# A change to a kernel

A Trainium2 kernel in Tile. Each change is traced through the code before it is run; then its result is given, and at the end why.

## The inputs

From the reference program:

~~~python
D_MODEL = 2048
BATCH = 1
SEQ = 256
DEPTH = 1
NSA_HEADS = 8
NSA_KV_GROUPS = 2
NSA_HEAD_DIM = 128
CMP_LEN = 32
CMP_STRIDE = 16
SLC_BLOCK = 64
SLC_TOPK = 8
WINDOW = 512
WIN_QBLOCK = 128
SLC_QBLOCK = 64
SSD_INNER = D_MODEL
SSD_HEAD_DIM = 64
SSD_HEADS = SSD_INNER // SSD_HEAD_DIM
SSD_GROUPS = 4
SSD_STATE = 128
SSD_CONV = 4
SSD_CHUNK = 128
RET_HEADS = 4
RET_QK_DIM = 128
RET_V_DIM = 256
RET_CHUNK = 128
D_FF = -(-8 * D_MODEL // (3 * 256)) * 256
NSA_Q = NSA_HEADS * NSA_HEAD_DIM
NSA_KV = NSA_KV_GROUPS * NSA_HEAD_DIM
SSD_BC = SSD_GROUPS * SSD_STATE
SSD_CONV_DIM = SSD_INNER + 2 * SSD_BC
RET_QK = RET_HEADS * RET_QK_DIM
RET_V = RET_HEADS * RET_V_DIM
IN_SPLITS = (NSA_Q, 6 * NSA_KV, 3 * NSA_HEADS, SSD_INNER, SSD_CONV_DIM, SSD_HEADS, 2 * RET_QK, RET_V, RET_V, 3 * D_MODEL)
D_IN = sum(IN_SPLITS)
NEG_INF = -1e30
FORCE_SCORE = 1e9
EPS = 1e-6
kernel_name = 'hybrid_nsa_ssd_retention_block'
_first_inputs = setup_inputs
_narrow_inputs = setup_inputs
~~~

The reference program's inputs, by name, type and shape:

~~~text
x: float32 [1, 256, 2048]
norm_mix: float32 [1, 2048]
w_in: float32 [1, 2048, 16952]
cmp_k_pe: float32 [1, 32, 128]
cmp_k_w1: float32 [1, 4096, 128]
cmp_k_w2: float32 [1, 128, 128]
cmp_v_pe: float32 [1, 32, 128]
cmp_v_w1: float32 [1, 4096, 128]
cmp_v_w2: float32 [1, 128, 128]
conv_w: float32 [1, 4, 3072]
conv_b: float32 [1, 3072]
dt_bias: float32 [1, 32]
a_log: float32 [1, 32]
d_skip: float32 [1, 32]
ssd_norm: float32 [1, 2048]
ret_norm: float32 [1, 4, 256]
p_nsa: float32 [1, 1024, 2048]
p_ssd: float32 [1, 2048, 2048]
p_ret: float32 [1, 1024, 2048]
w_out: float32 [1, 2048, 2048]
norm_ffn: float32 [1, 2048]
w_gate: float32 [1, 2048, 5632]
w_up: float32 [1, 2048, 5632]
w_down: float32 [1, 5632, 2048]
norm_final: float32 [2048]
~~~

## The kernel

This version passes the check below. Parts that the changes do not touch are left out, as marked.

~~~python
import math
from collections import deque
from contextlib import ExitStack
import numpy as np
import concourse.bass as bass
import concourse.tile as tile
from concourse import mybir
F32 = mybir.dt.float32
F32R = mybir.dt.float32r
AF = mybir.ActivationFunctionType
OP = mybir.AluOpType
AX = mybir.AxisListType
PSUM = bass.MemoryType.PSUM
DRAM = bass.MemoryType.DRAM
P = 128
D = 2048
S = 256
NT = 2
KD = D // P
D_FF = 5632
KF = D_FF // P
EPS = 1e-6
NEG = -1e32
O_Q, O_KV, O_Z, O_X, O_B, O_C = 0, 1024, 2584, 4632, 6680, 7192
O_RQ, O_RV, O_RG, O_MG = 7736, 8760, 9784, 10808
NSA_SLOPES = [2.0 ** -(i + 1) for i in range(8)]
NCMP = 15
NC2 = 32
CMP_LEN, CMP_STRIDE = 32, 16
def _constants():
# ... lines 31 to 38 left out
    diff = (i[:, None] - i[None, :]).astype(np.float64)
# ... lines 40 to 57 left out
    for names in ([n for n in parts if n not in late + nsa], late, nsa):
        o = 0
        for n in names:
            off[n] = (o, o + parts[n].shape[1])
            o += parts[n].shape[1]
        packed.append(np.ascontiguousarray(np.concatenate([parts[n] for n in names], axis=1)))
    return (*packed, off)
_CST, _CSTR, _CSTN, _COFF = _constants()
_POFF = {}
def _params(i):
    def cols(a, n):
        return np.asarray(a).reshape(n, P).T
    parts = {
        "nmix": cols(i["norm_mix"], 16),
# ... lines 72 to 77 left out
        "vpe": np.asarray(i["cmp_v_pe"])[0].T,
        "dtb": np.broadcast_to(np.asarray(i["dt_bias"]), (P, 32)),
        "alog": np.broadcast_to(np.asarray(i["a_log"]), (P, 32)),
        "dskip": np.broadcast_to(np.asarray(i["d_skip"]), (P, 32)),
    }
    o = 0
    for n, a in parts.items():
        _POFF[n] = (o, o + a.shape[1])
        o += a.shape[1]
    return np.ascontiguousarray(np.concatenate(list(parts.values()), axis=1))
def _build(tc, a):
    nc = tc.nc
    ctx = ExitStack()
    w_in = a["w_in"]
    def pool(name, bufs=1, side=None, space=None, waits="tile"):
        kw = {}
        if space is not None:
            kw["space"] = space
        if side is not None:
            kw["side"] = side
        if space is not DRAM:
            kw["reuse_waits"] = waits
        es = ExitStack()
        p = es.enter_context(tc.tile_pool(name=name, bufs=bufs, **kw))
        return p, es
    cp, _c = pool("const", side="right")
    ctx.enter_context(_c)
    rawp, _c = pool("raw", 4, side="right")
    ctx.enter_context(_c)
    hlp, _c = pool("hl", 4)
    ctx.enter_context(_c)
    ap_, _c = pool("acts")
    ctx.enter_context(_c)
    mp, _c = pool("main", 4, space=PSUM)
    ctx.enter_context(_c)
    xp, _c = pool("aux", 4, space=PSUM)
    ctx.enter_context(_c)
    dp, _c = pool("bounce", 1, space=DRAM)
    ctx.enter_context(_c)
    def act(out, in_, func, **kw):
        nc.scalar.activation(out, in_, func, **kw)
    V = nc.vector
    def aux(name="ax"):
        return xp.tile([P, 512], F32, tag="ax", name=name)
    cst = cp.tile([P, _CST.shape[1]], F32, name="cst")
    prm = cp.tile([P, a["prm"].shape[1]], F32, name="prm")
    with tc.high_priority(offset=100000):
        nc.scalar.dma_start(prm, a["prm"])
    def C(n, of=None):
        lo, hi = _COFF[n]
        return (cst if of is None else of)[:, lo:hi]
    def R(n):
        lo, hi = _POFF[n]
        return prm[:, lo:hi]
    ident = C("ident")
    tri = C("tri")
    mhalf = cp.tile([P, 8], F32, name="mhalf")
    nc.gpsimd.memset(mhalf, -0.5)
    hconv = cp.tile([P, 120], F32, name="hconv")
    def transpose(out, in_):
        n = in_.shape[0]
        nc.tensor.transpose(out, in_, ident[:n, :n])
    def rsqrt(out, in_, scale, eps):
        n = out.shape[1]
        nc.gpsimd.tensor_scalar(out, in_, scale, eps, OP.mult, OP.add)
        nc.gpsimd.tensor_tensor(out, out, mhalf[:, :n], OP.pow)
    urgent, steady, slow = deque(), deque(), deque()
    def pump():
        for q in (urgent, steady, slow):
            if q:
                try:
                    next(q[0])
                except StopIteration:
                    q.popleft()
                return
    def drain(*queues):
        for q in queues:
            while q:
                for _ in q.popleft():
                    pass
    def pause(n):
        for _ in range(n):
            yield
    def stream(xh, xl, K, w, c0, n, evac, tail=0, before=None, fine=False):
        ps = [mp.tile([P, 512], F32, tag="mp", name=f"mp{t}") for t in range(NT)]
        cnt = 0
        held = []
        for kq in range(0, K, 2):
            if before is not None:
                before(kq)
            parts = lambda kq: [slice(0, 1), slice(1, 2)] if fine and kq == 0 else [slice(0, 2)]
            raw = rawp.tile([P, 2, 512], F32, tag="raw", name="raw")
            src = w[kq * P:(kq + 2) * P, c0:c0 + n].rearrange("(k p) c -> p k c", p=P)
            wh = hlp.tile([P, 2, 512], F32R, tag="wh", name="wh")
            wl = hlp.tile([P, 2, 512], F32R, tag="wl", name="wl")
            with tc.high_priority(offset=3000):
                for ks in parts(kq):
                    nc.sync.dma_start(raw[:, ks, :n], src[:, ks, :])
                    act(wh[:, ks, :n], raw[:, ks, :n], AF.Copy)
                    V.tensor_tensor(wl[:, ks, :n], raw[:, ks, :n], wh[:, ks, :n], OP.subtract)
            if kq == K - 4:
                drain(urgent)
            held += [(kq + kk, kk, t, wh, wl) for kk in range(2) for t in range(NT)]
            if kq >= K - 2 * tail and kq < K - 2:
                continue
            if tail and kq == K - 2:
                held.sort(key=lambda e: (e[2], e[0]))
            for k, kk, t, h, l in held:
                ts = slice(t * P, (t + 1) * P)
                o = ps[t][:, :n]
                for i, (xx, ww) in enumerate(((xh, h), (xh, l), (xl, h))):
                    mm = nc.tensor.matmul(o, xx[:, k, ts], ww[:, kk, :n], start=(k == 0 and i == 0),
                                          stop=(k == K - 1 and i == 2))
                    if tail and k >= K - 2 * tail:
                        tc.keep_in_program_order(mm)
                    cnt += 1
                    if cnt % 3 == 0:
                        pump()
                if tail and k == K - 1 and t < NT - 1:
                    evac(t, ps[t][:, :n])
            held = []
        drain(urgent, steady)
        for t in range(NT - 1 if tail else 0, NT):
            evac(t, ps[t][:, :n])
    def to_features(src, c0, scale, s0, dh, dl, k0):
        for b in range(0, 4, 2):
            ps = aux("tf")
            for bb in range(2):
                for t in range(NT):
                    transpose(ps[:, bb * S + t * P: bb * S + (t + 1) * P],
                              src[:, t, c0 + (b + bb) * P: c0 + (b + bb + 1) * P])
                    yield
            for bb in range(2):
                k = k0 + b + bb
                pv = ps[:, bb * S:(bb + 1) * S]
                sv = scale[:, s0 + b + bb: s0 + b + bb + 1]
                act(dh[:, k, :], pv, AF.Copy, scale=sv)
                V.scalar_tensor_tensor(dl[:, k, :], pv, sv, dh[:, k, :], OP.mult, OP.subtract)
    def exchange(pl, src, queue, tag="tq", bufs=1):
        tq = pl.tile([P, 4, 8, 32], F32, tag=tag, name="tq", bufs=bufs)
        st = pl.tile([P, 4, 8, 32], F32, tag="xs", name="st_x", bufs=1)
        for t in range(NT):
            V.transpose(tq.rearrange("p b (f t) q -> p t f b q", t=NT)[:, t], src[:, t, :].rearrange("p (f b q) -> p f b q", f=4, b=4))
        for x in range(4):
            for b in range(4):
                queue.dma_start(st[32 * b:32 * b + 32, x], tq[32 * x:32 * x + 32, b])
        return st
    def quarters(d, k, n):
        return d[:, k:k + n, :].rearrange("p f (t a q) -> p a (f t) q", t=NT, a=4)
    def task_exchange(pl, src, dh, dl, k0, scale=None, gap=24, **kw):
        st = exchange(pl, src, nc.gpsimd, **kw)
        yield from pause(gap)
        oh, ol = quarters(dh, k0, 4), quarters(dl, k0, 4)
        if scale is not None:
            for f in range(4):
                v = st.rearrange("p a (f t) q -> p f a (t q)", f=4)[:, f]
                V.tensor_scalar(v, v, scale[:, f:f + 1], None, OP.mult)
        act(oh, st, AF.Copy)
        V.tensor_tensor(ol, st, oh, OP.subtract)
    uh = ap_.tile([P, KD, S], F32R, tag="ah", name="uh")
    ul = ap_.tile([P, KD, S], F32R, tag="al", name="ul")
    xt_pool, xt_es = pool("xt", side="right")
    xT = xt_pool.tile([P, KD, S], F32, name="xT")
    xsq = xt_pool.tile([P, 2, S], F32, name="xsq")
    xTr = a["xT"].rearrange("(k p) t -> p k t", p=P)
    ones = cp.tile([P, 1], F32, name="ones")
    nc.gpsimd.memset(ones, 1.0)
    idle = xt_pool.tile([P, 384], F32, name="idle")
    V.memset(idle, 0.0)
    warm = cp.tile([P, 1], F32, name="warm")
    def load_x(k, queue):
        queue.dma_start(xT[:, k, :], xTr[:, k, :])
    def use_x(k):
        sv = R("nmix")[:, k:k + 1]
        act(uh[:, k, :], xT[:, k, :], AF.Copy, scale=sv)
        V.scalar_tensor_tensor(ul[:, k, :], xT[:, k, :], sv, uh[:, k, :], OP.mult, OP.subtract)
    def square_x(k):
        if k < 2:
            act(xsq[:, k, :], xT[:, k, :], AF.Square)
        else:
            act(xT[:, k, :], xT[:, k, :], AF.Square)
            V.tensor_tensor(xsq[:, k % 2, :], xsq[:, k % 2, :], xT[:, k, :], OP.add)
    rstd = cp.tile([P, 2], F32, name="rstd")
    hrstd = cp.tile([P, 2], F32, name="hrstd")
    def row_norm(ps):
        for t in range(NT):
            for i in range(2):
                nc.tensor.matmul(ps[:, t:t + 1], xsq[:, i, t * P:(t + 1) * P], ones, start=(i == 0), stop=(i == 1))
        ssq = cp.tile([P, 2], F32, name="ssq")
        V.tensor_copy(ssq, ps[:, 0:2])
        rsqrt(rstd, ssq, 1.0 / D, EPS)
        V.tensor_scalar(hrstd, rstd, 0.5, None, OP.mult)
        V.tensor_scalar(hconv[:, 0:96], R("convw"), 0.5, None, OP.mult)
        V.tensor_scalar(hconv[:, 96:120], R("convb"), 0.5, None, OP.mult)
    def proj(c0, n, evac, **kw):
        stream(uh, ul, KD, w_in, c0, n, evac, **kw)
    nyp, ny_es = pool("nsay")
    cbst = [nyp.tile([P, CMP_LEN // 2, P], F32R, tag=f"yn{i}", name=f"cbst{i}") for i in range(2)]
    bp, b_es = pool("bigT")
    ysh = bp.tile([P, KD, S], F32R, tag="bh", name="ysh")
    ysl = bp.tile([P, KD, S], F32R, tag="bl", name="ysl")
    np1, np1_es = pool("nsa1")
    def evac_to(get, scale=None):
        box = []
        def f(t, ps):
            if not box:
                box.append(get())
            n = ps.shape[1]
            act(box[0][:, t, :n], ps, AF.Copy, scale=(rstd if scale is None else scale)[:, t:t + 1])
        f.box = box
        return f
    def conv_pair(src, c0, ch, dst):
        ps = aux("cv")
        for b in range(2):
            for t in range(NT):
                transpose(ps[:, b * S + t * P: b * S + (t + 1) * P],
                          src[:, t, c0 + b * P: c0 + (b + 1) * P])
                yield
        for b in range(2):
            c = ch + b
            pv = ps[:, b * S:(b + 1) * S]
            d = dst[:, b, :]
            act(d, pv, AF.Identity, scale=hconv[:, 72 + c:73 + c], bias=hconv[:, 96 + c:97 + c])
            for j in range(1, 4):
                wj = hconv[:, (3 - j) * 24 + c:(3 - j) * 24 + c + 1]
                V.scalar_tensor_tensor(d[:, j:], pv[:, :S - j], wj, d[:, j:], OP.mult, OP.add)
        th = sp_.tile([P, 2, S], F32, tag="th", name="th", bufs=2)
        act(th, dst, AF.Tanh)
        V.scalar_tensor_tensor(dst, th, 1.0, dst, OP.add, OP.mult)
    HN = 1056
    hpieces = ((0, 512), (512, 256), (768, 288))
    hps = [[(mp if c == 0 else xp).tile([P, 512], F32, tag="mp" if c == 0 else "ax", name="hp") for _ in range(NT)]
           for c in range(3)]
    with tc.high_priority(offset=90000):
        load_x(0, nc.sync)
        act(warm, ones, AF.Tanh)
        use_x(0)
        pre = hps[2][1]
        for i in range(4):
            nc.tensor.matmul(pre[:, 0:256], idle[:, 0:P], idle[:, P:384], start=True, stop=True)
    for k in range(KD):
        raw = xt_pool.tile([P, HN], F32, tag="hraw", name="hraw", bufs=5)
        wh = xt_pool.tile([P, HN], F32R, tag="hwh", name="hwh", bufs=3)
        wl = xt_pool.tile([P, HN], F32R, tag="hwl", name="hwl", bufs=3)
        with tc.high_priority(offset=3000):
            if k == 0:
                for c0, n in hpieces[:1] + ((512, 544),):
                    nc.sync.dma_start(raw[:, c0:c0 + n], w_in[0:P, O_B + c0:O_B + c0 + n])
                load_x(1, nc.sync)
            else:
                nc.sync.dma_start(raw, w_in[k * P:(k + 1) * P, O_B:O_B + HN])
                if k + 1 < KD:
                    load_x(k + 1, nc.sync)
            if k > 0:
                use_x(k)
            for c0, n in (hpieces[:1] + ((512, 544),) if k < 2 else ((0, HN),)):
                act(wh[:, c0:c0 + n], raw[:, c0:c0 + n], AF.Copy)
                V.tensor_tensor(wl[:, c0:c0 + n], raw[:, c0:c0 + n], wh[:, c0:c0 + n], OP.subtract)
        if k >= 2:
            square_x(k - 2)
        for c, (c0, n) in enumerate(hpieces):
            for t in range(NT):
                ts = slice(t * P, (t + 1) * P)
                for i, (xx, ww) in enumerate(((uh, wh), (uh, wl), (ul, wh))):
                    nc.tensor.matmul(hps[c][t][:, 0:n], xx[:, k, ts], ww[:, c0:c0 + n],
                                     start=(k == 0 and i == 0), stop=(k == KD - 1 and i == 2))
    nc.sync.dma_start(cst, a["cst"])
    for k in (KD - 2, KD - 1):
        square_x(k)
# ... lines 347 to 349 left out
    bt = sp_.tile([P, NT, 512], F32, tag="t4a", name="bt")
    ct = sp_.tile([P, NT, 544], F32, tag="t4b", name="ct")
# ... lines 352 to 354 left out
        c0, n = hpieces[c]
        for t in range(NT):
            act(ct[:, t, c0 - 512:c0 - 512 + n], hps[c][t][:, 0:n], AF.Copy, scale=rstd[:, t:t + 1])
    bc = sp_.tile([P, 8, S], F32, name="bc")
    btok = sp_.tile([P, 4, P], F32, name="btok")
    sm = sp_.tile([P, 10, 64], F32, name="sm")
    def task_b():
        yield from pause(4)
        for c in range(0, 4, 2):
            yield from conv_pair(bt, c * P, 16 + c, bc[:, c:c + 2, :])
        yield from pause(10)
        ps = aux("bk")
        for g in range(4):
            transpose(ps[:, g * P:(g + 1) * P], bc[:, g, 0:P])
            yield
        act(btok, ps.rearrange("p (g n) -> p g n", g=4), AF.Copy)
    steady.append(task_b())
    steady.append(conv_pair(ct, 0, 20, bc[:, 4:6, :]))
    def s64(i):
        return sm[:, i, :]
    def s3(i):
        return sm[:, i, :].rearrange("p (t h) -> p t h", t=NT)
# ... lines 377 to 379 left out
    adram = dp.tile([32, NT, P], F32, name="adram")
    def task_dt():
# ... lines 382 to 397 left out
        ps = aux("acum")
# ... lines 399 to 404 left out
        act_t = sp_.tile([32, NT, P], F32, name="act_t")
# ... lines 406 to 410 left out
    def h8(v):
        return v.rearrange("p (h q) -> p h q", h=8)
    def b64(v):
        return v.unsqueeze(2).broadcast_to([P, 8, 64])
    erows, ys, zs = {}, {}, {}
    def task_decay(g):
        hs = slice(8 * g, 8 * g + 8)
        erow = erows[g] = sp_.tile([P, 8, NT, P], F32, tag="e8", name="erow", bufs=2)
# ... lines 419 to 421 left out
        ps = aux("cb")
# ... lines 423 to 426 left out
        cbm = sp_.tile([P, NT, P], F32, tag="cbm", name="cbm")
# ... lines 428 to 446 left out
    def task_x(g, xg):
        hs = slice(8 * g, 8 * g + 8)
        erow = erows[g]
        xc = sp_.tile([P, 4, S], F32, tag="xc", name="xc")
# ... lines 451 to 453 left out
        xdt = sp_.tile([P, NT, 512], F32, tag="xdt", name="xdt")
        y = ys[g] = sp_.tile([P, NT, 512], F32, tag="y", name="y")
        xw = sp_.tile([P, 512], F32, tag="xw", name="xw")
# ... lines 457 to 466 left out
        ps = aux("st")
        nc.tensor.matmul(ps, btok[:, g, :], xw, start=True, stop=True)
        yield
        prev = sp_.tile([P, 512], F32, tag="prev", name="prev")
# ... lines 471 to 478 left out
        ps = aux("yo")
        nc.tensor.matmul(ps, bc[:, 4 + g, P:S], prev, start=True, stop=True)
        yield
        yo = sp_.tile([P, 512], F32, tag="prev", name="yo")
        V.tensor_tensor(h8(yo), h8(ps), b64(eac[:, hs]), OP.mult)
        V.tensor_tensor(y[:, 1, :], y[:, 1, :], yo, OP.add)
    def task_z(g, zg):
        y = ys[g]
        sq = sp_.tile([P, 4], F32, tag="sq", name="sq")
        for t in range(NT):
            th = sp_.tile([P, 512], F32, tag="th", name="thz", bufs=2)
# ... lines 490 to 497 left out
    for g in range(4):
        steady.append(task_decay(g))
        ev = evac_to(lambda: sp_.tile([P, NT, 512], F32, tag="t4a", name="xg"))
        proj(O_X + 512 * g, 512, ev)
        steady.append(task_x(g, ev.box[0]))
        ev = evac_to(lambda: sp_.tile([P, NT, 512], F32, tag="t4b", name="zg"), hrstd)
        proj(O_Z + 512 * g, 512, ev)
        steady.append(task_z(g, ev.box[0]))
    n4 = lambda nm: (lambda: np1.tile([P, NT, 512], F32, tag="n4", name=nm, bufs=2))
# ... lines 507 to 511 left out
    merged = mpool.tile([P, NT, D], F32, name="merged")
    gp, g_es = pool("mgate", side="right")
    np2, np2_es = pool("nsa2", side="right")
    NK = 2 * S + 16
    kTh = np2.tile([P, 2, NK], F32R, name="kTh")
    kTl = np2.tile([P, 2, NK], F32R, name="kTl")
    vth = np2.tile([P, NT, 2, S], F32R, name="vth")
    vtl = np2.tile([P, NT, 2, S], F32R, name="vtl")
    gates = np2.tile([P, NT, 24], F32, name="gates")
    blk = {}
    for b in range(2):
        blk[b] = np2.tile([P, CMP_LEN, NC2], F32, tag="bp", name=f"blk{b}", bufs=2)
    vch = np2.tile([P, 2, P], F32R, name="vch")
    vcl = np2.tile([P, 2, P], F32R, name="vcl")
    cstn = np2.tile([P, _CSTN.shape[1]], F32, name="cstn")
    nc.gpsimd.dma_start(cstn, a["cstn"])
    pcz = np2.tile([P, 4, P], F32, name="pcz")
    cscr = np2.tile([P, 2, NK], F32, tag="w1", name="cscr", bufs=2).rearrange("p a b -> p (a b)")
    hs, w2, uz = (cscr[:, i * S:(i + 1) * S].rearrange("p (b e) -> p b e", b=2) for i in range(3))
    u = cscr[:, 3 * S:4 * S].rearrange("p (i n) -> p i n", i=4)
    fold = cscr[:, 4 * S:4 * S + NC2]
    def split(dh, dl, src):
        act(dh, src, AF.Copy)
        V.tensor_tensor(dl, src, dh, OP.subtract)
    def mm3(out, lh, ll, rh, rl, start=True, stop=True):
        nc.tensor.matmul(out, lh, rh, start=start, stop=False)
        yield
        nc.tensor.matmul(out, lh, rl, start=False, stop=False)
        yield
        nc.tensor.matmul(out, ll, rh, start=False, stop=stop)
        yield
# ... lines 543 to 567 left out
    def task_compress():
# ... lines 569 to 571 left out
        ps = aux("c1")
        for q in range(8):
            raw = rawp.tile([P, 4, 2, P], F32, tag="raw", name="craw")
            wh = hlp.tile([P, 4, 2 * P], F32R, tag="wh", name="cwh")
            wl = hlp.tile([P, 4, 2 * P], F32R, tag="wl", name="cwl")
# ... lines 577 to 606 left out
        ps = aux("c2")
# ... lines 608 to 616 left out
        ps = aux("kt")
# ... lines 618 to 629 left out
    box = {}
    def evac_v(t, b, ps):
        act(vth[:, t, b, :], ps, AF.Copy, scale=rstd[:, t:t + 1])
        V.scalar_tensor_tensor(vtl[:, t, b, :], ps, rstd[:, t:t + 1], vth[:, t, b, :], OP.mult, OP.subtract)
    def evac_ks(t, ps):
        if t == 0:
            box["ks"] = n4("ks")()
        act(box["ks"][:, t, 0:S], ps[:, 0:S], AF.Copy, scale=rstd[:, t:t + 1])
        evac_v(t, 0, ps[:, S:2 * S])
# ... lines 639 to 644 left out
    def evac_vw(t, ps):
        evac_v(t, 1, ps[:, 0:S])
        act(gates[:, t, :], ps[:, S:S + 24], AF.Tanh, scale=hrstd[:, t:t + 1])
        V.tensor_scalar(gates[:, t, :], gates[:, t, :], 1.0, 0.5, OP.add, OP.mult)
    proj(O_KV + 1280, 280, evac_vw)
    qT = {}
    def task_q(g, q):
        qT[g] = [np2.tile([P, 4, S], F32R, tag=n, name=n) for n in ("qTh", "qTl")]
# ... lines 653 to 664 left out
    def task_attend(g, t):
        nk = (t + 1) * P
        qs = slice(t * P, (t + 1) * P)
        gt = gates[:, t, 12 * g:12 * g + 12].rearrange("p (j b) -> p j b", j=4)
        st = np2.tile([P, 4, 12], F32, tag="st", name="st", bufs=2)
# ... lines 670 to 673 left out
        for j in range(4):
            h = 4 * g + j
            if j % 2 == 0:
                pt = np2.tile([P, 2, NK], F32, tag="w1", name="pt", bufs=2)
# ... lines 678 to 684 left out
        def wide(i, j=None):
            v = pts[i]
            ap = [list(v.ap[0]), [NK, 2], [nk + 16, 2], [1, nk]]
            w = bass.AP(tensor=v.tensor, offset=v.offset, ap=ap)
            return w if j is None else w[:, j]
# ... lines 690 to 709 left out
        ps = aux("pcT")
# ... lines 711 to 713 left out
        pT = np2.tile([P, 2, 512], F32R, tag="bp", name="pcT", bufs=2)
        split(pT[:, 0, :], pT[:, 1, :], ps)
        todo = [(vch[:, g, :], vcl[:, g, :], pT[:, 0, :], pT[:, 1, :])]
        for b in range(2):
            for kb in range(t + 1):
# ... lines 719 to 723 left out
                pT = np2.tile([P, 2, 512], F32R, tag="bp", name="pT", bufs=2)
# ... lines 725 to 732 left out
    def nsa_queries(g):
        ev = evac_to(n4("q"))
        proj(O_Q + 512 * g, 512, ev)
        steady.append(task_q(g, ev.box[0]))
        for t in range(NT):
            slow.append(task_attend(g, t))
    ynh = nyp.tile([P, 8, S], F32R, tag="yn0", name="ynh")
    ynl = nyp.tile([P, 8, S], F32R, tag="yn1", name="ynl")
    nsa_queries(0)
    def merge(b, yh, yl, K, w, after=None, chunks=range(4)):
        for c in chunks:
            cs = slice(c * 512, (c + 1) * 512)
            box = []
            def ev_gate(t, ps):
                if not box:
                    box.append(gp.tile([P, NT, 512], F32, tag="gt", name="gt"))
                act(box[0][:, t, :], ps, AF.Tanh, scale=hrstd[:, t:t + 1])
            proj(O_MG + b * D + c * 512, 512, ev_gate)
            gt = box[0]
            def ev_p(t, ps):
                if b == 1:
                    V.scalar_tensor_tensor(merged[:, t, cs], gt[:, t, :], 1.0, ps, OP.add, OP.mult)
                else:
                    V.scalar_tensor_tensor(gt[:, t, :], gt[:, t, :], 1.0, ps, OP.add, OP.mult)
                    nc.gpsimd.tensor_tensor(merged[:, t, cs], merged[:, t, cs], gt[:, t, :], OP.add)
            stream(yh, yl, K, w, c * 512, 512, ev_p)
            if after is not None:
                after(c)
    merge(1, ysh, ysl, KD, a["p_ssd"], chunks=(0,))
    drain(slow)
    nsa_queries(1)
    merge(1, ysh, ysl, KD, a["p_ssd"], chunks=(1, 2, 3))
    drain(slow)
    np2_es.close()
    np1_es.close()
    b_es.close()
    ryp, ry_es = pool("rety")
    yrh = ryp.tile([P, 8, S], F32R, name="yrh")
    yrl = ryp.tile([P, 8, S], F32R, name="yrl")
    rp, r_es = pool("ret")
    cstr = rp.tile([P, _CSTR.shape[1]], F32, name="cstr")
    nc.gpsimd.dma_start(cstr, a["cstr"])
    rqT = rp.tile([P, 4, S], F32, name="rqT")
    rkT = rp.tile([P, 4, S], F32, name="rkT")
    qdT = rp.tile([P, 4, P], F32, name="qdT")
    kd = rp.tile([P, 4, P], F32, name="kd")
    rv = rp.tile([P, NT, 1024], F32, name="rv")
    rg = rp.tile([P, NT, 1024], F32, name="rg")
    yy = rp.tile([P, NT, 1024], F32, name="yy")
    rq = rp.tile([P, NT, 512], F32, tag="r4", name="rq", bufs=2)
    rk = rp.tile([P, NT, 512], F32, tag="r4", name="rk", bufs=2)
    def task_rt(src, dst):
        yield from pause(3)
        for hp in range(2):
# ... lines 787 to 792 left out
            pv = ps.rearrange("p (j l) -> p j l", j=2)
            act(dst[:, 2 * hp:2 * hp + 2, :], pv, AF.Copy)
            if src is rq:
                V.tensor_tensor(qdT[:, 2 * hp:2 * hp + 2, :], pv[:, :, P:S],
                                C("qdec", cstr).rearrange("p (h l) -> p h l", h=4)[:, 2 * hp:2 * hp + 2, :], OP.mult)
        if src is rk:
            V.tensor_tensor(kd, rk[:, 0, :].rearrange("p (h d) -> p h d", h=4),
                            C("kdec", cstr).unsqueeze(2).broadcast_to([P, 4, P]), OP.mult)
    def task_ret(heads):
        yield from pause(3)
        for h in heads:
            vs = slice(h * 256, (h + 1) * 256)
            ps = aux("rs")
            for t in range(NT):
                ts = slice(t * P, (t + 1) * P)
                nc.tensor.matmul(ps[:, ts], rkT[:, h, ts], rqT[:, h, ts], start=True, stop=True)
                yield
            sT = rp.tile([P, NT, P], F32, tag="sT", name="sT", bufs=2)
            V.tensor_tensor(sT, ps[:, 0:S].rearrange("p (t l) -> p t l", t=NT),
                            C("dmat", cstr)[:, h * P:(h + 1) * P].unsqueeze(1).broadcast_to([P, NT, P]), OP.mult)
            ps = aux("rp")
            nc.tensor.matmul(ps[:, 0:256], kd[:, h, :], rv[:, 0, vs], start=True, stop=True)
            yield
            rprev = rp.tile([P, 256], F32, tag="rprev", name="rprev", bufs=2)
            act(rprev, ps[:, 0:256], AF.Copy)
            yield from pause(4)
            ps = aux("ry")
            nc.tensor.matmul(ps[:, 0:256], sT[:, 0, :], rv[:, 0, vs], start=True, stop=True)
            yield
            nc.tensor.matmul(ps[:, 256:512], sT[:, 1, :], rv[:, 1, vs], start=True, stop=False)
            yield
            nc.tensor.matmul(ps[:, 256:512], qdT[:, h, :], rprev, start=False, stop=True)
            yield
            bn = rp.tile([P, NT, 10], F32, tag="bn", name="bn", bufs=2)
            for t in range(NT):
                V.bn_stats(bn[:, t, 0:6], ps[:, t * 256:(t + 1) * 256])
                V.bn_aggr(bn[:, t, 6:8], bn[:, t, 0:6])
                rsqrt(bn[:, t, 8:9], bn[:, t, 7:8], 1.0, EPS)
                V.tensor_scalar(yy[:, t, vs], ps[:, t * 256:(t + 1) * 256], bn[:, t, 6:7], bn[:, t, 8:9],
                                OP.subtract, OP.mult)
    def task_rg(c):
        cs = slice(c * 512, (c + 1) * 512)
        for t in range(NT):
            th = rp.tile([P, 512], F32, tag="rth", name="rth", bufs=2)
            act(th, rg[:, t, cs], AF.Tanh)
            V.scalar_tensor_tensor(rg[:, t, cs], th, 1.0, rg[:, t, cs], OP.add, OP.mult)
            V.tensor_tensor(yy[:, t, cs], yy[:, t, cs], rg[:, t, cs], OP.mult)
        yield from task_exchange(rp, yy[:, :, cs], yrh, yrl, 4 * c, R("retn")[:, 4 * c:4 * c + 4])
    proj(O_RQ, 512, evac_to(lambda: rq))
    steady.append(task_rt(rq, rqT))
    proj(O_RQ + 512, 512, evac_to(lambda: rk))
    steady.append(task_rt(rk, rkT))
    for c in range(2):
        proj(O_RV + 512 * c, 512, evac_to(lambda: rv[:, :, c * 512:(c + 1) * 512]))
        steady.append(task_ret((2 * c, 2 * c + 1)))
    for c in range(2):
        proj(O_RG + 512 * c, 512, evac_to(lambda: rg[:, :, c * 512:(c + 1) * 512], hrstd))
        steady.append(task_rg(c))
    merge(0, ynh, ynl, 8, a["p_nsa"])
    r_es.close()
    mtp, mt_es = pool("mT")
    mh = mtp.tile([P, KD, S], F32R, name="mh")
    ml = mtp.tile([P, KD, S], F32R, name="ml")
    def task_merged(c):
        if c < 3:
            yield from pause(2)
            yield from task_exchange(mtp, merged[:, :, c * 512:(c + 1) * 512], mh, ml, c * 4)
            return
        yield from pause(6)
        for t in range(NT):
# ... lines 863 to 866 left out
            pv = ps.rearrange("p (b q) -> p b q", b=4)
            o = (slice(None), slice(4 * c, 4 * c + 4), slice(t * P, (t + 1) * P))
            act(mh[o], pv, AF.Copy)
            V.tensor_tensor(ml[o], pv, mh[o], OP.subtract)
    merge(2, yrh, yrl, 8, a["p_ret"],
          after=lambda c: urgent.append(task_merged(c)))
    fh = ap_.tile([P, KD, S], F32R, tag="ah", name="fh")
    fl = ap_.tile([P, KD, S], F32R, tag="al", name="fl")
    sq2 = cp.tile([P, NT, 4], F32, name="sq2")
    r2 = cp.tile([P, 3, NT], F32, name="r2")
    xres = a["x"].rearrange("(t p) c -> p t c", p=P)
    box = {}
    def open_x2():
        g_es.close()
        m_es.close()
        x2p, box["x2es"] = pool("x2", side="right")
        box["x2"] = x2p.tile([P, NT, D], F32, name="x2")
        for c in range(4):
            nc.gpsimd.dma_start(box["x2"][:, :, c * 512:(c + 1) * 512], xres[:, :, c * 512:(c + 1) * 512])
        box["tmp"], box["tmpes"] = pool("ftmp", side="right")
    def task_f(c):
        if c < 3:
            yield from pause(2)
            yield from task_exchange(box["tmp"], box["x2"][:, :, c * 512:(c + 1) * 512], fh, fl, c * 4,
                                     R("nffn")[:, 4 * c:4 * c + 4], tag="hb", bufs=2)
        else:
            yield from pause(4)
            yield from to_features(box["x2"], c * 512, R("nffn"), c * 4, fh, fl, c * 4)
    for c in range(4):
        cs = slice(c * 512, (c + 1) * 512)
        def ev_o(t, ps):
            if c == 0 and t == 0:
                open_x2()
            x2 = box["x2"]
            V.scalar_tensor_tensor(x2[:, t, cs], ps, 0.5, x2[:, t, cs], OP.mult, OP.add)
            jk = box["tmp"].tile([P, 512], F32, tag="jk", name="jk", bufs=2)
            act(jk, x2[:, t, cs], AF.Square, accum_out=sq2[:, t, c:c + 1])
        stream(mh, ml, KD, a["w_out"], c * 512, 512, ev_o)
        urgent.append(task_f(c))
    x2, tmp_p, x2_es, tmp_es = box["x2"], box["tmp"], box["x2es"], box["tmpes"]
    V.tensor_reduce(r2[:, 0, :], sq2, AX.X, OP.add)
    rsqrt(r2[:, 0, :], r2[:, 0, :], 1.0 / D, EPS)
    V.tensor_scalar(r2[:, 1, :], r2[:, 0, :], 0.5, None, OP.mult)
    V.tensor_tensor(r2[:, 2, :], r2[:, 0, :], r2[:, 1, :], OP.mult)
    mt_es.close()
    ry_es.close()
    ny_es.close()
    hp_, h_es = pool("hT")
    hh = hp_.tile([P, KF, S], F32R, name="hh")
    hl = hp_.tile([P, KF, S], F32R, name="hl")
    def task_hidden(hb, i):
        yield from pause(2)
        yield from task_exchange(tmp_p, hb, hh, hl, 4 * i, tag="hb", bufs=2)
    for i in range(11):
        hbox = []
        def ev_g(t, ps):
            if not hbox:
                hbox.append(tmp_p.tile([P, NT, 512], F32, tag="hb", name="hb", bufs=2))
            th = tmp_p.tile([P, 512], F32, tag="jk", name="fth", bufs=2)
            act(th, ps, AF.Tanh, scale=r2[:, 1, t:t + 1])
            V.scalar_tensor_tensor(hbox[0][:, t, :], th, 1.0, ps, OP.add, OP.mult)
        stream(fh, fl, KD, a["w_gate"], i * 512, 512, ev_g)
        hb = hbox[0]
        def ev_u(t, ps):
            V.scalar_tensor_tensor(hb[:, t, :], hb[:, t, :], r2[:, 2, t:t + 1], ps, OP.mult, OP.mult)
        stream(fh, fl, KD, a["w_up"], i * 512, 512, ev_u)
        urgent.append(task_hidden(hb, i))
    nfb = ap_.tile([P, D], F32, tag="ah", name="nfb")
    nc.gpsimd.dma_start(nfb, a["norm_final"].broadcast_to([P, D]))
    sq3 = cp.tile([P, NT, 4], F32, name="sq3")
    r3 = cp.tile([P, NT], F32, name="r3")
    outr = a["out"].rearrange("(t p) c -> p t c", p=P)
    for c in range(4):
        cs = slice(c * 512, (c + 1) * 512)
        def ev_d(t, ps):
            xv, rc = x2[:, t, cs], r3[:, t:t + 1]
            jk = tmp_p.tile([P, 512], F32, tag="jk", name="jk3", bufs=2)
            if c < 3:
                V.tensor_tensor(xv, xv, ps, OP.add)
                act(jk, xv, AF.Square, accum_out=sq3[:, t, c:c + 1])
                V.tensor_tensor(xv, xv, nfb[:, cs], OP.mult)
                if c == 2:
                    V.tensor_reduce(rc, sq3[:, t, 0:3], AX.X, OP.add)
                    V.tensor_scalar(rc, rc, 1.0 / D, EPS, OP.mult, OP.add)
                return
            with tc.high_priority(offset=6000):
                for i in range(2):
                    hs = slice(i * 256, (i + 1) * 256)
                    V.tensor_tensor(xv[:, hs], xv[:, hs], ps[:, hs], OP.add)
                    act(jk[:, hs], xv[:, hs], AF.Square, accum_out=sq3[:, t, 2 + i:3 + i])
                V.tensor_tensor(sq3[:, t, 2:3], sq3[:, t, 2:3], sq3[:, t, 3:4], OP.add)
                V.scalar_tensor_tensor(rc, sq3[:, t, 2:3], 1.0 / D, rc, OP.mult, OP.add)
                nc.gpsimd.tensor_tensor(rc, rc, mhalf[:, 0:1], OP.pow)
                for q in range(4):
                    qs = slice(q * 512, (q + 1) * 512)
                    if q == 3:
                        V.scalar_tensor_tensor(x2[:, t, qs], x2[:, t, qs], rc, nfb[:, qs], OP.mult, OP.mult)
                    elif q == 1:
                        act(x2[:, t, qs], x2[:, t, qs], AF.Copy, scale=rc)
                    else:
                        V.tensor_scalar(x2[:, t, qs], x2[:, t, qs], rc, None, OP.mult)
                    (nc.scalar if q == 1 else nc.sync).dma_start(outr[:, t, qs], x2[:, t, qs])
        stream(hh, hl, KF, a["w_down"], c * 512, 512, ev_d, tail=3 if c == 3 else 0)
    h_es.close()
    tmp_es.close()
    x2_es.close()
    ctx.close()
def _arrays(i):
    i = {k: np.asarray(v) for k, v in i.items()}
    arr = {"x": i["x"][0], "xT": i["x"][0].T, "prm": _params(i), "cst": _CST, "cstr": _CSTR, "cstn": _CSTN, "norm_final": i["norm_final"].reshape(1, D)}
    for n in ("w_in", "cmp_k_w1", "cmp_k_w2", "cmp_v_w1", "cmp_v_w2", "p_nsa", "p_ssd", "p_ret",
              "w_out", "w_gate", "w_up", "w_down"):
        arr[n] = i[n][0]
    return {n: np.ascontiguousarray(v) for n, v in arr.items()}
def kernel(**inputs):
    import concourse.bacc as bacc
    from concourse.bass_utils import run_bass_kernel_spmd
    nc = bacc.Bacc("TRN2", target_bir_lowering=False, num_devices=1)
    arrays, aps = {}, {}
    for n, v in _arrays(inputs).items():
        arrays[f"in_{n}_dram"] = v
        aps[n] = nc.dram_tensor(f"in_{n}_dram", v.shape, mybir.dt.from_np(v.dtype), kind="ExternalInput").ap()
    aps["out"] = nc.dram_tensor("out_0_dram", (S, D), F32, kind="ExternalOutput").ap()
    with tile.TileContext(nc, schedule_with_timeline_sim=True) as tc:
        _build(tc, aps)
    r = run_bass_kernel_spmd(nc, [arrays], core_ids=[0])
    return np.asarray(r.results[0]["out_0_dram"]).reshape(1, S, D)
~~~

## The check

Each version is built for the chip and then run in the instruction-level simulator with its race detector on. The run must end, and the outputs must be finite and agree with the reference within bounds. A version can fail by a data race, a semaphore race, a deadlock, NaN or inf, wrong values, a read of memory that it has not written, or a refusal by the build. The simulator fills memory that was never written with NaN and refuses most reads of bytes that still belong to an earlier tile. Tile gives a tile its slot at its first write; tiles of one tag take their slots in the order in which the code first writes them, while other ready work may be reordered; a deadlock over slots is found when the kernel is built.

## Change 1, to the kernel above

~~~diff
--- before.py
+++ after.py
@@ -199,6 +199,119 @@
         drain(urgent, steady)
         for t in range(NT - 1 if tail else 0, NT):
             evac(t, ps[t][:, :n])
+    def stream_pair(xh, xl, K, srcs, cps, mps, order, X, capture, evac, tail=0):
+        names = ("c11", "c12", "c21", "c22")
+        C = [cps.tile([P, 512], F32, tag="mp" if cps is mp else "ax", name=n) for n in names]
+        M = [mps.tile([P, 512], F32, tag="mp" if mps is mp else "ax", name=n) for n in ("m1", "m5", "m6", "m7")] if X else []
+        todo = {}
+        last_s = max((n for n, j in enumerate(order) if j in X), default=-1)
+        uses = []
+        for n, j in enumerate(order):
+            if j in X:
+                uses += ["c11", "m1", "c12", "m5", "m7", "m6", "c21"]
+            else:
+                uses += [c for c in names for _ in range(2)]
+        left = {n: uses.count(n) for n in set(uses)}
+        total = dict(left)
+        bank = dict(zip(names + ("m1", "m5", "m6", "m7"), C + M))
+        cnt = [0]
+        def prod(o, ah, al, bh, bl, fixed=False):
+            first, last = left[o] == total[o], left[o] == 1
+            left[o] -= 1
+            for i, (xx, ww) in enumerate(((ah, bh), (ah, bl), (al, bh))):
+                mm = nc.tensor.matmul(bank[o], xx, ww, start=first and i == 0, stop=last and i == 2)
+                if fixed:
+                    tc.keep_in_program_order(mm)
+                cnt[0] += 1
+                if cnt[0] % 3 == 0:
+                    pump()
+        def halves(h, l, v):
+            act(h, v, AF.Copy)
+            V.tensor_tensor(l, v, h, OP.subtract)
+        held = []
+        for n, j in enumerate(order):
+            raws = [rawp.tile([P, 2, 512], F32, tag="raw", name="raw") for _ in range(2)]
+            tiles = lambda: [hlp.tile([P, 2, 512], F32R, tag=t, name=t) for t in ("wh", "wl")]
+            with tc.high_priority(offset=3000):
+                for r, (w, c0) in zip(raws, srcs):
+                    nc.sync.dma_start(r, w[2 * j * P:(2 * j + 2) * P, c0:c0 + 512].rearrange("(k p) c -> p k c", p=P))
+                ra, rb = raws
+                h1, l1 = tiles()
+                halves(h1, l1, ra)
+                if j in X:
+                    h2, l2 = tiles()
+                    halves(h2[:, 1], l2[:, 1], rb[:, 1])
+                    V.tensor_tensor(ra[:, 0], ra[:, 0], rb[:, 0], OP.add)
+                    V.tensor_tensor(rb[:, 0], rb[:, 0], rb[:, 1], OP.add)
+                    V.tensor_tensor(rb[:, 1], rb[:, 1], ra[:, 0], OP.add)
+                    h4, l4 = tiles()
+                    halves(h4, l4, rb)
+                    V.tensor_tensor(ra[:, 1], ra[:, 1], rb[:, 1], OP.add)
+                    h3, l3 = tiles()
+                    halves(h3, l3, ra)
+                else:
+                    h2, l2 = tiles()
+                    halves(h2, l2, rb)
+            a_ = lambda t, kk: [v[:, 2 * j + kk, t * P:(t + 1) * P] for v in (xh, xl)]
+            if j in X:
+                x3, x5, x6, x7 = X[j]
+                prod("m1", *a_(0, 0), h1[:, 0], l1[:, 0])
+                prod("c11", *a_(0, 1), h1[:, 1], l1[:, 1])
+                prod("c12", *x3, h2[:, 1], l2[:, 1])
+                prod("m7", *x7, h4[:, 0], l4[:, 0])
+                prod("m6", *x6, h4[:, 1], l4[:, 1])
+                prod("m5", *x5, h3[:, 0], l3[:, 0])
+                prod("c21", *a_(1, 1), h3[:, 1], l3[:, 1])
+                if n == last_s:
+                    capture(*M)
+            else:
+                for c, (h, l) in enumerate(((h1, l1), (h2, l2))):
+                    for kk in range(2):
+                        for t in range(NT):
+                            held.append((t, c, n, kk, a_(t, kk), h[:, kk], l[:, kk]))
+                if n >= len(order) - tail and n < len(order) - 1:
+                    continue
+                if tail and n == len(order) - 1:
+                    held.sort(key=lambda e: e[:4])
+                for m, (t, c, _, _, x, h, l) in enumerate(held):
+                    o = f"c{t + 1}{c + 1}"
+                    prod(o, *x, h, l, fixed=bool(tail) and n == len(order) - 1)
+                    if tail and left[o] == 0 and (t, c) != (1, 1):
+                        evac(t, c, bank[o])
+                held = []
+            if n == len(order) - 4:
+                drain(urgent)
+        drain(urgent, steady)
+        if tail:
+            evac(1, 1, bank["c22"])
+        else:
+            for t in range(NT):
+                for c in range(2):
+                    evac(t, c, bank[f"c{t + 1}{c + 1}"])
+    def block_sums(xh, xl, j0, n, pl, ah, al):
+        def blk(v, t, kk):
+            return v.rearrange("p (j k) s -> p j k s", k=2)[:, j0:j0 + n, kk, t * P:(t + 1) * P]
+        def put(i, v):
+            act(ah[:, :, i, :], v, AF.Copy)
+            V.tensor_tensor(al[:, :, i, :], v, ah[:, :, i, :], OP.subtract)
+        def new():
+            return pl.tile([P, n, P], F32, tag="jk", name="bs", bufs=3)
+        def diff(a_, b_):
+            d, e = new(), new()
+            V.tensor_tensor(d, blk(xh, *a_), blk(xh, *b_), OP.subtract)
+            V.tensor_tensor(e, blk(xl, *a_), blk(xl, *b_), OP.subtract)
+            V.tensor_tensor(d, d, e, OP.add)
+            return d
+        v = diff((1, 0), (1, 1))
+        put(1, v)
+        for i, b_, op in ((2, (0, 0), OP.subtract), (0, (0, 1), OP.add)):
+            u = new()
+            V.tensor_tensor(u, v, blk(xh, *b_), op)
+            V.tensor_tensor(u, u, blk(xl, *b_), op)
+            put(i, u)
+            v = u
+        put(3, diff((0, 0), (1, 0)))
+        return {j0 + k: tuple((ah[:, k, i, :], al[:, k, i, :]) for i in range(4)) for k in range(n)}
     def to_features(src, c0, scale, s0, dh, dl, k0):
         for b in range(0, 4, 2):
             ps = aux("tf")
@@ -899,7 +1012,7 @@
                 open_x2()
             x2 = box["x2"]
             V.scalar_tensor_tensor(x2[:, t, cs], ps, 0.5, x2[:, t, cs], OP.mult, OP.add)
-            jk = box["tmp"].tile([P, 512], F32, tag="jk", name="jk", bufs=2)
+            jk = box["tmp"].tile([P, 512], F32, tag="jk", name="jk", bufs=3)
             act(jk, x2[:, t, cs], AF.Square, accum_out=sq2[:, t, c:c + 1])
         stream(mh, ml, KD, a["w_out"], c * 512, 512, ev_o)
         urgent.append(task_f(c))
@@ -922,7 +1035,7 @@
         def ev_g(t, ps):
             if not hbox:
                 hbox.append(tmp_p.tile([P, NT, 512], F32, tag="hb", name="hb", bufs=2))
-            th = tmp_p.tile([P, 512], F32, tag="jk", name="fth", bufs=2)
+            th = tmp_p.tile([P, 512], F32, tag="jk", name="fth", bufs=3)
             act(th, ps, AF.Tanh, scale=r2[:, 1, t:t + 1])
             V.scalar_tensor_tensor(hbox[0][:, t, :], th, 1.0, ps, OP.add, OP.mult)
         stream(fh, fl, KD, a["w_gate"], i * 512, 512, ev_g)
@@ -931,42 +1044,73 @@
             V.scalar_tensor_tensor(hb[:, t, :], hb[:, t, :], r2[:, 2, t:t + 1], ps, OP.mult, OP.mult)
         stream(fh, fl, KD, a["w_up"], i * 512, 512, ev_u)
         urgent.append(task_hidden(hb, i))
-    nfb = ap_.tile([P, D], F32, tag="ah", name="nfb")
-    nc.gpsimd.dma_start(nfb, a["norm_final"].broadcast_to([P, D]))
+    X = {}
+    xs_h, xs_l = (ap_.tile([P, 8, 4, P], F32R, tag=t_, name=n_) for t_, n_ in (("ah", "xsh"), ("al", "xsl")))
+    for i in (0, 4):
+        X.update(block_sums(hh, hl, i, 4, tmp_p, xs_h[:, i:i + 4], xs_l[:, i:i + 4]))
+    nfbs = [tmp_p.tile([P, D // 2], F32, tag="hb", name=f"nfb{i}", bufs=2) for i in range(2)]
     sq3 = cp.tile([P, NT, 4], F32, name="sq3")
     r3 = cp.tile([P, NT], F32, name="r3")
     outr = a["out"].rearrange("(t p) c -> p t c", p=P)
-    for c in range(4):
+    def nf(c):
+        return nfbs[c // 2][:, (c % 2) * 512:(c % 2 + 1) * 512]
+    def ev_d(c, t, ps):
         cs = slice(c * 512, (c + 1) * 512)
-        def ev_d(t, ps):
-            xv, rc = x2[:, t, cs], r3[:, t:t + 1]
-            jk = tmp_p.tile([P, 512], F32, tag="jk", name="jk3", bufs=2)
-            if c < 3:
-                V.tensor_tensor(xv, xv, ps, OP.add)
-                act(jk, xv, AF.Square, accum_out=sq3[:, t, c:c + 1])
-                V.tensor_tensor(xv, xv, nfb[:, cs], OP.mult)
-                if c == 2:
-                    V.tensor_reduce(rc, sq3[:, t, 0:3], AX.X, OP.add)
-                    V.tensor_scalar(rc, rc, 1.0 / D, EPS, OP.mult, OP.add)
-                return
-            with tc.high_priority(offset=6000):
-                for i in range(2):
-                    hs = slice(i * 256, (i + 1) * 256)
-                    V.tensor_tensor(xv[:, hs], xv[:, hs], ps[:, hs], OP.add)
-                    act(jk[:, hs], xv[:, hs], AF.Square, accum_out=sq3[:, t, 2 + i:3 + i])
-                V.tensor_tensor(sq3[:, t, 2:3], sq3[:, t, 2:3], sq3[:, t, 3:4], OP.add)
-                V.scalar_tensor_tensor(rc, sq3[:, t, 2:3], 1.0 / D, rc, OP.mult, OP.add)
-                nc.gpsimd.tensor_tensor(rc, rc, mhalf[:, 0:1], OP.pow)
-                for q in range(4):
-                    qs = slice(q * 512, (q + 1) * 512)
-                    if q == 3:
-                        V.scalar_tensor_tensor(x2[:, t, qs], x2[:, t, qs], rc, nfb[:, qs], OP.mult, OP.mult)
-                    elif q == 1:
-                        act(x2[:, t, qs], x2[:, t, qs], AF.Copy, scale=rc)
-                    else:
-                        V.tensor_scalar(x2[:, t, qs], x2[:, t, qs], rc, None, OP.mult)
-                    (nc.scalar if q == 1 else nc.sync).dma_start(outr[:, t, qs], x2[:, t, qs])
-        stream(hh, hl, KF, a["w_down"], c * 512, 512, ev_d, tail=3 if c == 3 else 0)
+        xv, rc = x2[:, t, cs], r3[:, t:t + 1]
+        jk = tmp_p.tile([P, 512], F32, tag="jk", name="jk3", bufs=3)
+        if c < 3:
+            V.tensor_tensor(xv, xv, ps, OP.add)
+            act(jk, xv, AF.Square, accum_out=sq3[:, t, c:c + 1])
+            V.tensor_tensor(xv, xv, nf(c), OP.mult)
+            if c == 2:
+                V.tensor_reduce(rc, sq3[:, t, 0:3], AX.X, OP.add)
+                V.tensor_scalar(rc, rc, 1.0 / D, EPS, OP.mult, OP.add)
+            return
+        with tc.high_priority(offset=6000):
+            for i in range(2):
+                hs = slice(i * 256, (i + 1) * 256)
+                V.tensor_tensor(xv[:, hs], xv[:, hs], ps[:, hs], OP.add)
+                act(jk[:, hs], xv[:, hs], AF.Square, accum_out=sq3[:, t, 2 + i:3 + i])
+            V.tensor_tensor(sq3[:, t, 2:3], sq3[:, t, 2:3], sq3[:, t, 3:4], OP.add)
+            V.scalar_tensor_tensor(rc, sq3[:, t, 2:3], 1.0 / D, rc, OP.mult, OP.add)
+            nc.gpsimd.tensor_tensor(rc, rc, mhalf[:, 0:1], OP.pow)
+            for q in range(4):
+                qs = slice(q * 512, (q + 1) * 512)
+                if q == 3:
+                    V.scalar_tensor_tensor(x2[:, t, qs], x2[:, t, qs], rc, nf(3), OP.mult, OP.mult)
+                elif q == 1:
+                    act(x2[:, t, qs], x2[:, t, qs], AF.Copy, scale=rc)
+                else:
+                    V.tensor_scalar(x2[:, t, qs], x2[:, t, qs], rc, None, OP.mult)
+                (nc.scalar if q == 1 else nc.sync).dma_start(outr[:, t, qs], x2[:, t, qs])
+    def spread(first, std, fast, last):
+        mid = std[first:len(std) - last]
+        out = std[:first]
+        for n, j in enumerate(fast):
+            out += [j] + mid[n * len(mid) // len(fast):(n + 1) * len(mid) // len(fast)]
+        return out + std[len(std) - last:]
+    for c in (0, 2):
+        def capture(m1, m5, m6, m7):
+            x = [[x2[:, t, (c + n) * 512:(c + n + 1) * 512] for n in range(2)] for t in range(NT)]
+            u, f = (tmp_p.tile([P, 512], F32, tag="jk", name=n, bufs=3) for n in ("u", "m5s"))
+            act(u, m1, AF.Copy)
+            act(f, m5, AF.Copy)
+            V.tensor_tensor(x[0][0], x[0][0], m1, OP.add)
+            V.tensor_tensor(u, u, m6, OP.add)
+            V.tensor_tensor(x[0][1], x[0][1], f, OP.add)
+            V.tensor_tensor(x[0][1], x[0][1], u, OP.subtract)
+            V.tensor_tensor(u, u, m7, OP.add)
+            V.tensor_tensor(x[1][0], x[1][0], u, OP.add)
+            V.tensor_tensor(x[1][1], x[1][1], f, OP.add)
+            V.tensor_tensor(x[1][1], x[1][1], u, OP.subtract)
+        if c == 0:
+            for i in range(2):
+                nc.gpsimd.dma_start(nfbs[i], a["norm_final"][:, i * (D // 2):(i + 1) * (D // 2)].broadcast_to([P, D // 2]))
+        std = list(range(8, KF // 2))
+        fast = list(range(8))
+        order = spread(5, std, fast, 2) if c == 0 else spread(1, std, fast, 3)
+        stream_pair(hh, hl, KF, [(a["w_down"], c * 512), (a["w_down"], c * 512 + 512)], *((mp, xp) if c == 0 else (xp, mp)),
+                    order, X, capture, lambda t, n, ps: ev_d(c + n, t, ps), tail=3 if c else 0)
     h_es.close()
     tmp_es.close()
     x2_es.close()
~~~

### Trace

1. Hunks in order.
 - Hunk 1 adds `stream_pair`. It takes four C banks and four M banks (tags `mp`/`ax`), two `raw` tiles per step, and 2 or 4 `wh`/`wl` pairs per step. It also adds `block_sums` (`jk` scratch, three slots; writes `ah`/`al` tiles).
 - Hunks 2 and 3 set tag `jk` from `bufs=2` to `bufs=3`.
 - Hunk 4 drops `nfb` from tag `ah`, puts `xs_h`/`xs_l` in `ah`/`al`, and puts two `nfbs` of [P, 1024] in tag `hb` of `tmp_p`. It moves `ev_d` to a (c, t, ps) signature, and adds `spread`, `capture` and two `stream_pair` passes over `w_down`.

2. Is the seven-product algebra right? In a fast step `ra` = (B11, B21) and `rb` = (B12, B22).
 - After the adds, h4 = (B12+B22, B11+B12+B22) and h3 = (B11+B12, B11+B12+B21+B22).
 - `block_sums` gives x5 = A21-A22, x6 = x5-A11, x3 = x6+A12, x7 = A11-A21.
 - C12 = c12 + m5 - m1 - m6. The B11 terms cancel, B12 leaves A11 and B22 leaves A12.
 - C21 = c21 + m1 + m6 + m7. B11 leaves A21, B21 leaves A22, and B12 and B22 cancel.
 - C22 = c22 + m5 - m1 - m6 - m7 leaves A21·B12 + A22·B22. C11 is c11 + m1.
 The signs in `capture` agree with all four.

3. Are the start/stop flags right? `uses` counts one each of c11, m1, c12, m5, m7, m6, c21 per fast step, and two of each C per standard step. That is 8 for each M, 8+28 for c11, c12 and c21, and 28 for c22. `first = left[o] == total[o]` gives one start per bank, and each bank is its own tile. Since `left` is shared between uses and `prod`, each bank stops on its last product. Closed.

4. Are the PSUM operands legal? Each `capture` vector instruction has one PSUM input (m1, m6 or m7) and one SBUF input; m5 is copied by `act` first. Four tiles of `mp` and four of `ax` fill the 8 banks, and `task_hidden` uses no `aux`. The swap for c = 2 takes `ax` for C and `mp` for M, after the earlier evacuation and capture. Closed.

5. Does `block_sums` read unwritten `hh`? It reads j = 0..7, that is k = 0..15, written by `task_hidden(…, 0..3)`, long since drained. `xs_h` is 8·4·128·4 = 16384 bytes, the same as `fh` at 16·256·4. `fh` is last read in the `w_up` stream of i = 10, before. The three-slot `jk` use peaks at v, d, e or v, u, so it fits.

6. What is the state of `urgent` at this point? The last trip i = 10 ends with `stream(... w_up ...)`, which drains, and then `urgent.append(task_hidden(hb, i))`. Nothing between that line and the first `stream_pair` calls `pump` or `drain`. So task 10 has issued nothing: `hb`(10) is written but not yet read by its transpose, and hh[40:44] is unwritten.

7. Order of c = 0: `std` = 8..21, first five 8..12, mid = 13..19, last 20, 21. The result has 22 entries with j = 20, 21 at n = 20, 21. `if n == len(order) - 4: drain(urgent)` runs at n = 18, so in program order hh[40:44] is written before it is read. This read is fine if the task can run.

8. Can it run? Tag `hb` of `tmp_p` has `bufs=2`. `exchange` allocates `tq = pl.tile(..., tag=tag, bufs=bufs)` with `tag="hb", bufs=2` for task 10. First writes under that tag from here on are as follows.
 - `hb`(10), already written, in one slot. It stays held until `V.transpose(tq..., src[:, t, :]...)` has read it.
 - `nfbs[0]`, by the gpsimd DMA in `if c == 0:` before `stream_pair`. It takes the other slot once tq(9) is freed by its DMAs.
 - `nfbs[1]`, by the second DMA. It needs `hb`(10)'s slot.
 - tq(10), pumped inside `stream_pair`.

9. Does `hb`(10) get freed for `nfbs[1]`? Its last reader is the transpose into tq(10), whose first write comes after `nfbs[1]` in code order. tq(10) must therefore wait for a slot behind `nfbs[1]`, while `nfbs[1]` waits for that transpose. This is a cycle.
 Would another order help? If tq(10) went before `nfbs[1]`, both slots would be held by `nfbs[0]` and `hb`(10). `nfbs[0]` is read last by `nf(1)` in `ev_d(1, 1)`, after the c banks complete, and those need hh[40:44] from tq(10). It is still a cycle. The finding holds on every schedule allowed.

10. Remaining slots: `wh`/`wl` in a fast step. Four tiles h1, h2, h4, h3 fit 4 slots, and the products follow in the same step. The matmul order m1, c11 (h1), c12 (h2), h4, h3 lets tiles free in allocation order. Closed.

11. The tail with `tail=3` in pass c = 2: for n = 19 and n = 20 the code does `continue`, keeping `held`, and n = 21 flushes. Each standard step makes two `wh` tiles, so h1/h2 of n = 19, 20, 21 is six tiles against `pool("hl", 4)`.
 - h1(21) needs h1(19)'s slot.
 - After `held.sort(key=lambda e: e[:4])` the order is (t, c, n, kk). Products (0, 0, 21, ·) read h1(21) and come before (1, 0, 19, ·), the last reader of h1(19).
 - `fixed` is true there, so `tc.keep_in_program_order(mm)` pins that order.
 This is a second cycle, independent of step 9. The old `stream` with `tail=3` held three `wh` tiles, which fit four slots.

12. Raw tiles: two per step against four slots, with in-place adds before `halves` of h4 and h3. `halves(h1, l1, ra)` reads `ra` before `ra[:, 0]` is changed, and tile dependencies order that.

13. Output path: for t = 0, `ev_d(2, 0)` sets `rc` before `ev_d(3, 0)` uses it, given the sort. `capture` for columns c and c+1 precedes their `ev_d`, since j in X ends before n = 19. No value fault is seen.

14. Space: visible totals at the end are acts 32, hT 88, hl 32, raw 16, x2 16 and tmp 8+4+6 KiB, making 202 KiB, plus `const`. The width of `const` rests on `_constants` and `_params`, which are partly left out, so the total cannot be formed. This remains a lesser risk of refusal.

15. Weighing: the `hb` cycle of steps 8 and 9 is met first, at the start of the `w_down` phase. The `wh` cycle of step 11 would follow in the second pass. Both are slot waits that no schedule resolves, and a slot deadlock is found at build. A space refusal is possible but not shown. The forecast is a deadlock.

Verdict before the run: it deadlocks (chance of passing: 3 in 100).

### Result

The version deadlocked.

~~~text
DeadlockException: Deadlock detected!
Tile nfb1_12536 (needed by I-12540, InstDMACopy from kernel.py::1108) is waiting for a slot of tag 'hb' of pool 'ftmp' (bufs=2); all of that tag's slots are held by hb_12330, nfb0_12535.
Tile wh_13475 (needed by I-13477, InstActivation from kernel.py::118) is waiting for a slot of tag 'wh' (without tag= or offset=, a tile's tag is its name) of pool 'hl' (bufs=4); all of that tag's slots are held by wh_13379, wh_13383, wh_13415, wh_13419.
Tile raw_13552 (needed by I-13554, InstDMACopy from kernel.py::237) is waiting for a slot of tag 'raw' (without tag= or offset=, a tile's tag is its name) of pool 'raw' (bufs=4); all of that tag's slots are held by raw_13471, raw_13472, raw_13507, raw_13508.
If the tiles on a line above must be live at the same time, raise bufs= for their tag or give some of them another tag.
  line 1134, in kernel: with tile.TileContext(nc, schedule_with_timeline_sim=True) as tc:
~~~

## Trying a fix

Step 9 found it: `nfb1_12536` waits for slots held by `hb_12330` and `nfb0_12535`; the `wh` and `raw` lines only queue behind. Task 10 must issue before the `nfbs` DMAs. The `wh` cycle of step 11 is unreached; `tail=2` holds four tiles.

~~~diff
--- before.py
+++ after.py
@@ -1105,4 +1105,5 @@
             V.tensor_tensor(x[1][1], x[1][1], u, OP.subtract)
         if c == 0:
+            drain(urgent)
             for i in range(2):
                 nc.gpsimd.dma_start(nfbs[i], a["norm_final"][:, i * (D // 2):(i + 1) * (D // 2)].broadcast_to([P, D // 2]))
@@ -1111,5 +1112,5 @@
         order = spread(5, std, fast, 2) if c == 0 else spread(1, std, fast, 3)
         stream_pair(hh, hl, KF, [(a["w_down"], c * 512), (a["w_down"], c * 512 + 512)], *((mp, xp) if c == 0 else (xp, mp)),
-                    order, X, capture, lambda t, n, ps: ev_d(c + n, t, ps), tail=3 if c else 0)
+                    order, X, capture, lambda t, n, ps: ev_d(c + n, t, ps), tail=2 if c else 0)
     h_es.close()
     tmp_es.close()
~~~

With the drain, tq(10) follows tq(9), `nfbs[0]` takes the slot of `hb`(10) after its transposes, and `nfbs[1]` that of tq(10) after its DMAs. The tail holds n = 20 and 21, four `wh` and four `wl` tiles against four slots each. No space is added. A PSUM slot wait, a space refusal or rounding of the seven products past the bounds could still show, but none is seen in the printed lines. Chance of passing: 87 in 100.

The patched version passed the check.

The pass confirms that draining task 10 ahead of the `nfbs` writes frees tag `hb`; the patched version was not run on a chip. No run was made with the drain and `tail=3`, so the need for `tail=2` rests on step 11's reading of the code. For the check the patch cures the fault. It gives up the pumped gaps of task 10's pauses and one step of the pinned tail. By the code, moving the `nfbs` DMAs after the drain inside `stream_pair` would keep those gaps; that was not run.

## Why change 1 failed

The deciding rule is in the check's statement: tiles of one tag are first written in the order in which the code writes them. A new tile therefore cannot wait on a reader whose own output is a later tile of that tag. In the original kernel the pending append was harmless, because `nfb` used tag `ah` of `ap_`, which task 10 does not write.

On a chip. The build stops while the instructions are being ordered, so no program exists and nothing reaches a chip.

The trace in hindsight. The forecast was right, and steps 6, 8 and 9 decided it. One sentence of step 4 is false as written: only three of the eight vector instructions in `capture` read PSUM (m1, m6 and m7, once each), and the other five read SBUF alone. Its conclusion, at most one PSUM input each, stands. Step 11's second cycle is sound on the code, but no run shows it: the message's `wh` line concerns the start of the second pass, and the patched version, with `tail=2`, holds only four `wh` tiles. Step 14's doubt about space did not come true: the patched version keeps every pool's size and passed.

To carry over. When a tile moves into a tag that other code writes too, list the tag's first writes in code order, with those of a queued task at the place where it is pumped or drained. Check that the last reader of the holder whose slot the new tile needs does not itself wait for the new tile or for a later tile of that tag.
